# A change to a kernel

A Trainium2 kernel in Tile. Each change is traced through the code before it is run; then its result is given, and at the end why.

## The inputs

From the reference program:

~~~python
D_MODEL = 1024
BATCH = 1
SEQ = 1024
DEPTH = 2
N_EVEN = (DEPTH + 1) // 2
N_ODD = DEPTH // 2
ALPHA = (2.0 * DEPTH) ** 0.25
BETA = (8.0 * DEPTH) ** -0.25
LN_EPS = 1e-5
CONV_DIM = D_MODEL // 2
CONV_WIDTH = 31
SGU_DIM = D_MODEL // 2
SGU_GROUPS = 4
SGU_GROUP_DIM = SGU_DIM // SGU_GROUPS
CHUNK = 128
AB_IN = 2 * CONV_DIM + 2 * SGU_DIM
AB_MIX = CONV_DIM + SGU_DIM
RWKV_HEAD = 64
RWKV_HEADS = D_MODEL // RWKV_HEAD
DECAY_LORA = 64
AAA_LORA = 64
GATE_LORA = 128
GN_EPS = 64e-5
FFN_HIDDEN = -(-8 * D_MODEL // (3 * 256)) * 256
kernel_name = 'hybrid_conv_sgu_rwkv7_deepnorm'
~~~

The reference program's inputs, by name, type and shape:

~~~text
x: float32 [1, 1024, 1024]
ab_w_in: float32 [1, 1024, 2048]
ab_b_in: float32 [1, 2048]
conv_w: float32 [1, 31, 1, 512]
conv_b: float32 [1, 512]
conv_norm_g: float32 [1, 512]
conv_norm_b: float32 [1, 512]
sgu_norm_g: float32 [1, 512]
sgu_norm_b: float32 [1, 512]
sgu_w: float32 [1, 4, 128, 128]
sgu_b: float32 [1, 4, 128]
ab_w_out: float32 [1, 1024, 1024]
ab_b_out: float32 [1, 1024]
rwkv_mu: float32 [1, 6, 1024]
rwkv_w_rkv: float32 [1, 3, 1024, 1024]
rwkv_w0: float32 [1, 1024]
rwkv_w_w1: float32 [1, 1024, 64]
rwkv_w_w2: float32 [1, 64, 1024]
rwkv_a0: float32 [1, 1024]
rwkv_a_w1: float32 [1, 1024, 64]
rwkv_a_w2: float32 [1, 64, 1024]
rwkv_g_w1: float32 [1, 1024, 128]
rwkv_g_w2: float32 [1, 128, 1024]
rwkv_k_k: float32 [1, 1024]
rwkv_k_a: float32 [1, 1024]
rwkv_r_k: float32 [1, 16, 64]
rwkv_ln_g: float32 [1, 1024]
rwkv_ln_b: float32 [1, 1024]
rwkv_w_out: float32 [1, 1024, 1024]
ffn_w_in: float32 [2, 1024, 5632]
ffn_w_out: float32 [2, 2816, 1024]
ln_mix_g: float32 [2, 1024]
ln_mix_b: float32 [2, 1024]
ln_ffn_g: float32 [2, 1024]
ln_ffn_b: float32 [2, 1024]
~~~

## The kernel

This version passes the check below. Parts that the changes do not touch are left out, as marked.

~~~python
from contextlib import ExitStack
import itertools
import math
import concourse.bass as bass
import concourse.tile as tile
from concourse import mybir
from concourse.masks import make_identity
F32 = mybir.dt.float32
F32R = mybir.dt.float32r
F16 = mybir.dt.float16
U8 = mybir.dt.uint8
U32 = mybir.dt.uint32
AF = mybir.ActivationFunctionType
ALU = mybir.AluOpType
PSUM = bass.MemoryType.PSUM
DRAM = bass.MemoryType.DRAM
P = 128
D = 1024
T = 1024
KT = 8
TH = 512
HID = 2816
NHT = HID // P
TAPS = 31
ALPHA = 4.0 ** 0.25
LN_EPS = 1e-5
GN_EPS = 64e-5
CDEC = math.exp(-0.5)
NH = 16
COLS = [("b_in", 12), ("conv_w", 2 * TAPS), ("conv_wp", 2 * 32), ("conv_b", 4), ("cn_g", 4), ("cn_b", 4),
        ("mu", 48), ("w0", 8), ("a0", 8), ("k_k", 8), ("k_a", 8), ("r_k", 8),
        ("mix0_g", 8), ("mix0_b", 8), ("ffn0_g", 8), ("ffn0_b", 8), ("mix1_g", 8), ("mix1_b", 8)]
COFF = {}
_o = 0
for _n, _c in COLS:
    COFF[_n] = _o
    _o += _c
NCOLS = _o
ROWS = ["ab_b_out", "mix0_g", "mix0_b", "ffn0_g", "ffn0_b", "mix1_g", "mix1_b", "ffn1_g", "ffn1_b",
        "rln_g", "rln_b"]
HROWS = ["b_v", "sn_g", "sn_b", "sgu_b"]
class Ctx:
    pass
def f(ap):
    return ap.bitcast(F32)
SLOT = 1056
N_ARENA, N_W, N_RAW, N_T = 34, 9, 3, 8
NB_A, NB_B, NB_C = 3, 3, 2
FIRST = 7
LN_A = {3: (0,), 4: (1,), 5: (2,), 6: (3,)}
JP = 4
KEEP = 6
BANKS = "bbbaaacc"
HP = 4
CH = 64
AHEAD = 4
INV = 1
ORDER = "ICIPCEIPDICPIECDICPICICPDICI"
SCAN_EARLY = 32
E_EARLY, E_LOAD, E_TURN, E_PER, E_LN = 2, (175, 153, 140, 29), 33, 1, 1
CONV_DVE = (0, 1)
CONV_PE = (2, 3)
CONV_B = 1
PUMP = dict(dve=5)
TB = 8
def build(tc, xT, xtok, w_ab, w_abv, w_abo, cols, rows, hrows, sguw, f_in, f_out, w_r, w_k, w_v, w_o,
          l_w1, l_a1, l_g1, l_w2, l_a2, l_g2, out, dbg=None):
    nc = tc.nc
    c = Ctx()
    c.tc, c.nc = tc, nc
    c.first_loads = None
    with ExitStack() as es:
        setup(c, es, rows, hrows)
        dram = es.enter_context(tc.tile_pool(name="dram", bufs=1, space=DRAM))
        xres = dram.tile([T, D], F32, name="xres")
        scr = {n: dram.tile([8, P, 8, P], F32, name=f"scr_{n}") for n in ("R", "K", "KN", "KA", "SW")}
        scrv = dram.tile([T, D], F32, name="scr_v")
        scry = dram.tile([T, D], F32, name="scr_y")
        def show(n, tiles):
            if dbg is not None and n in dbg:
                for i, a in enumerate(tiles):
                    nc.sync.dma_start(dbg[n][i * P:(i + 1) * P, :], a)
        res = [dram.tile([T, D], F32, name=f"res{i}") for i in range(2)]
        hscr = dram.tile([NHT, P, T], F32, name="scr_h")
        xc = phase_a(c, xT, xtok, w_ab, w_abv, w_abo, sguw, cols, res[0])
        def masks():
            c.scan = scan_const(c)
        x1 = ffn(c, 0, xc, f_in, f_out, "mix0", "ffn0", res[0], hscr, fp32_out=True, spill=xres, aside=masks)
        if dbg is not None and "b" in dbg:
            nc.sync.dma_start(dbg["b"], xres)
        scan = phase_d(c, scr, scrv, scry, l_g2)
        phase_c(c, x1, scr, scrv, w_r, w_k, w_v, l_w1, l_a1, l_g1, l_w2, l_a2, scan)
        if dbg is not None and "R" in dbg:
            for n in scr:
                nc.sync.dma_start(dbg[n], scr[n])
            nc.sync.dma_start(dbg["V"], scrv)
        xc = phase_e(c, scry, xres, w_o, scan, res[1])
        if dbg is not None and "Y" in dbg:
            nc.sync.dma_start(dbg["Y"], scry)
        ffn(c, 1, xc, f_in, f_out, "mix1", "ffn1", res[1], hscr, final=out)
def setup(c, es, rows, hrows):
    nc, tc = c.nc, c.tc
    const = es.enter_context(tc.tile_pool(name="const", bufs=1))
    c.pool = es.enter_context(tc.tile_pool(name="arena", bufs=1))
    c.psum = es.enter_context(tc.tile_pool(name="psum", bufs=1, space=PSUM))
    c.const = const
    colt = const.tile([P, NCOLS], F32, name="colt")
    c.colt = colt
    c.col = lambda n, i=0: colt[:, COFF[n] + i:COFF[n] + i + 1]
    c.colr = lambda n, i, k: colt[:, COFF[n] + i:COFF[n] + i + k]
    c.row = lambda n: rows[ROWS.index(n):ROWS.index(n) + 1, :]
    c.hrow = lambda n: hrows[HROWS.index(n):HROWS.index(n) + 1, :]
    c.ident = const.tile([P, P], F32, name="ident")
    make_identity(nc, c.ident)
    c.mhalf = const.tile([P, 64], F32, name="mhalf")
    nc.vector.memset(c.mhalf, -0.5)
def big(c, name, dtype=F32, cols=1024):
    t = c.pool.tile([P, SLOT * 4 // mybir.dt.size(dtype)], dtype, name=name, tag="big", bufs=N_ARENA)
    return t[:, 0:cols]
def tmp(c, name, dtype=F32):
    return c.pool.tile([P, 512], dtype, name=name, tag="t", bufs=N_T)
def small(c, shape, name, tag, bufs=4):
    return c.pool.tile(shape, F32, name=name, tag=tag, bufs=bufs)
def bank(c, which, name, shape=None, dtype=F32):
    return c.psum.tile(shape or [P, 512], dtype, name=name, tag="ps" + which,
                       bufs=dict(a=NB_A, b=NB_B, c=NB_C)[which])
def bcast_row(c, row_ap, n, name):
    t = c.pool.tile([P, 1024], F32, name=name, tag="row", bufs=2)
    c.nc.sync.dma_start(t[:, 0:n], row_ap[:, 0:n].to_broadcast([P, n]))
    return t
def raw_load(c, src, n=1024):
    raw = c.pool.tile([P, 1024], F32, name="wraw", tag="wraw", bufs=N_RAW)
    d = c.nc.sync.dma_start(raw[:, 0:n], src)
    if c.first_loads:
        after(c, d, c.first_loads)
    return raw
def load_unit(c, src, arena=False, lo_eng=None):
    nc = c.nc
    raw = raw_load(c, src)
    if arena:
        hi, lo = big(c, "whi", F32R), big(c, "wlo", F32R)
    else:
        hi = c.pool.tile([P, 1024], F32R, name="whi", tag="w", bufs=N_W)
        lo = c.pool.tile([P, 1024], F32R, name="wlo", tag="w", bufs=N_W)
    nc.scalar.copy(hi, raw)
    (lo_eng or nc.vector).tensor_tensor(lo, raw, f(hi), op=ALU.subtract)
    return hi, lo
def split(c, hi, lo, src, on_act=True, eng=None):
    nc = c.nc
    if on_act:
        nc.scalar.copy(hi, src)
    else:
        nc.vector.tensor_copy(hi, src)
    return (eng or nc.vector).tensor_tensor(lo, src, f(hi), op=ALU.subtract)
def pace(c, ins):
    return after(c, ins, c.last_mm)
def after(c, ins, dep):
    c.tc.add_manual_dep(ins.ins, dep.ins.name, mybir.DependencyInfo(
        mybir.DependencyClass.NoSync, mybir.DependencyReason.SCHED_ONLY), reason="pace")
    return ins
def act_half(c, name):
    r = []
    for q in range(4):
        hi = big(c, f"{name}h", F32R).rearrange("p (k t) -> p k t", k=2)
        lo = big(c, f"{name}l", F32R).rearrange("p (k t) -> p k t", k=2)
        r.append((hi, lo))
    return r
def mm3(c, ps, lhs, rhs, start, stop, ls, rs):
    nc = c.nc
    (ah, al), (bh, bl) = lhs, rhs
    nc.tensor.matmul(ps, ls(ah), rs(bh), start=start, stop=False)
    nc.tensor.matmul(ps, ls(ah), rs(bl), start=False, stop=False)
    c.last_mm = nc.tensor.matmul(ps, ls(al), rs(bh), start=False, stop=stop)
def proj_T(c, ps, unit, xs, m=P):
    for k in range(KT):
        mm3(c, ps, unit, xs[k // 2], k == 0, k == KT - 1, lambda w: w[:, k * m:(k + 1) * m],
            lambda a: a[:, k % 2, 0:TH])
def proj_tok(c, ps, units, xs, t, turn=None):
    for k in range(KT):
        mm3(c, ps, xs[k // 2], units[k // 2], k == 0, k == KT - 1, lambda a: a[:, k % 2, t * P:(t + 1) * P],
            lambda w: w[:, (k % 2) * 512:(k % 2) * 512 + 512])
        if turn:
            turn(k)
def norm_stats(c, n):
    return small(c, [P, n // 512, 6], "bst", f"bst{n // 512}")
def norm(c, dst, src, n, st=None, shift=False):
    nc = c.nc
    if st is None:
        st = norm_stats(c, n)
        for i in range(n // 512):
            nc.vector.bn_stats(st[:, i, :], src[:, i * 512:(i + 1) * 512])
    mv = small(c, [P, 2], "bmv", "bmv")
    nc.vector.bn_aggr(mv, st)
    ve = small(c, [P, 1], "ve", "ve")
    nc.vector.tensor_scalar_add(ve, mv[:, 1:2], LN_EPS)
    r = small(c, [P, 1], "rstd", "rstd")
    c.last_pow = nc.gpsimd.tensor_tensor(r, ve, c.mhalf[:, 0:1], op=ALU.pow)
    if dst is None and not shift:
        return mv[:, 0:1], r
    nb = small(c, [P, 1], "nb", "nb")
    nc.vector.scalar_tensor_tensor(nb, mv[:, 0:1], -1.0, r, op0=ALU.mult, op1=ALU.mult)
    if dst is None:
        return nb, r
    nc.scalar.activation(dst, src, AF.Identity, bias=nb, scale=r)
def ln_to_T(c, acc, tt, gname, dest, norms, fp32_out=False, st=None):
    nc = c.nc
    norm(c, acc, acc, D, st)
    nc.sync.dma_start(norms[tt * P:(tt + 1) * P, :], acc)
    h, col = tt // 4, (tt % 4) * P
    if not fp32_out:
        if tt % 2 == 0:
            for q in range(2):
                dest.x[q][tt // 2] = big(c, "xt").rearrange("p (u k t) -> p u k t", u=2, k=4)
    for q in range(2):
        pt = bank(c, "b", "pt", [P, 4, P])
        for j in range(4):
            nc.tensor.transpose(pt[:, j, :], acc[:, (q * 4 + j) * P:(q * 4 + j + 1) * P], c.ident)
        for j in range(4):
            k = q * 4 + j
            d = dest[h][k // 2][:, k % 2, 1 + col:1 + col + P] if fp32_out else dest.x[q][tt // 2][:, tt % 2, j, :]
            if j % 2 == 0:
                nc.vector.tensor_scalar(d, pt[:, j, :], c.col(gname + "_g", k), c.col(gname + "_b", k),
                                        op0=ALU.mult, op1=ALU.add)
            else:
                nc.scalar.activation(d, pt[:, j, :], AF.Identity, bias=c.col(gname + "_b", k),
                                     scale=c.col(gname + "_g", k))
        if not fp32_out and h == 0 and tt % 2:
            dest.put(c, ("11", "21")[q], tt // 2, dest.x[q][tt // 2])
class Seven:
    def __init__(self):
        self.x, self.B = [[None] * 4, [None] * 4], {}
    def put(self, c, name, u, src):
        if name not in self.B:
            self.B[name] = [tuple(big(c, "xc" + e, F32R).rearrange("p (k t) -> p k t", k=2) for e in "hl")
                            for _ in range(2)]
        s = slice(u % 2 * 256, u % 2 * 256 + 256)
        for e, (hi, lo) in enumerate(self.B[name]):
            v = lambda a: a[:, :, s].rearrange("p k (u t) -> p u k t", u=2)
            split(c, v(hi), v(lo), src[:, :, 2 * e:2 * e + 2, :])
    def combine(self, c):
        sub = lambda d, a, b: c.nc.vector.tensor_tensor(d, a, b, op=ALU.subtract)
        (x11, x12), (x21, x22) = [(x[0:2], x[2:4]) for x in self.x]
        for u in range(2):
            t2 = big(c, "t2").rearrange("p (u k t) -> p u k t", u=2, k=4)
            sub(x11[u], x12[u], x11[u])
            sub(t2, x22[u], x11[u])
            self.put(c, "t2", u, t2)
            sub(x21[u], x21[u], t2)
        for u in range(2):
            self.put(c, "t1", u, x11[u])
        for u in range(2):
            sub(x12[u], x22[u], x12[u])
            self.put(c, "t3", u, x12[u])
        for name, x in (("t4", x21), ("22", x22)):
            for u in range(2):
                self.put(c, name, u, x[u])
def ln_gain(c, x, rows):
    c.nc.gpsimd.tensor_tensor(x, x, rows[0], op=ALU.mult)
    c.nc.gpsimd.tensor_tensor(x, x, rows[1], op=ALU.add)
def ln_rows(c, name):
    return bcast_row(c, c.row(name + "_g"), D, "g_row"), bcast_row(c, c.row(name + "_b"), D, "b_row")
def phase_a(c, xT, xtok, w_ab, w_abv, w_abo, sguw, cols, res):
    nc = c.nc
    xs, loads = [], []
    def load_x(h, qs=range(4)):
        if len(xs) <= h:
            xs.append(act_half(c, "x"))
        for q in qs:
            raw = big(c, "xraw")
            loads.append(nc.sync.dma_start(raw, xT[h, :, q * 1024:(q + 1) * 1024]))
            if len(loads) > 1:
                after(c, loads[-1], loads[-2])
            split(c, xs[h][q][0], xs[h][q][1], raw.rearrange("p (k t) -> p k t", k=2))
    yin = [None] * 4
    consts = {}
    def load_consts():
        ca, cb, cc = big(c, "ca"), big(c, "cb"), big(c, "cc")
        for d, n in ((ca[:, 0:512], "b_v"), (ca[:, 512:], "sn_g"), (cb[:, 0:512], "sn_b"), (cb[:, 512:], "sgu_b")):
            nc.sync.dma_start(d, c.hrow(n).to_broadcast([P, 512]))
            consts[n] = d
        wsT = cc[:, 0:512].rearrange("p (g t) -> p g t", g=4)
        nc.sync.dma_start(wsT, sguw)
        nc.gpsimd.affine_select(wsT, wsT, pattern=[[0, 4], [1, P]], compare_op=ALU.is_ge, fill=0.0, base=0,
                                channel_multiplier=-1)
        consts["wsT"] = wsT
    acc = [None] * 8
    queue, co = {}, []
    def pump(n=None):
        for k, g in list(queue.items()):
            for _ in range(n or PUMP[k]):
                if next(g, "end") == "end":
                    del queue[k]
                    break
    ready = set()
    done = {(j, h): False for j in range(4) for h in range(2)}
    def drain(h):
        while not all(done[j, h] for j in range(4)):
            pump(1)
    def in_proj():
        for j in range(4):
            if j == 0:
# ... lines 302 to 304 left out
                load_x(0, [1, 2, 3])
                nc.sync.dma_start(c.colt, cols)
                load_x(1)
                c.first_loads = loads[FIRST]
            else:
                wv, wg = load_unit(c, w_ab[j]), load_unit(c, w_ab[4 + j])
            for h in range(2):
# ... lines 312 to 318 left out
                if j == h == 0:
                    co.extend([[big(c, "co").rearrange("p (k t) -> p k t", k=2) for _ in range(2)] for _ in range(2)])
                    queue.update(dve=conv_dve())
                    nc.vector.tensor_tensor(same, c.ident[:, 0:32], c.ident[:, 32:64], op=ALU.add)
                    nc.vector.tensor_tensor(same, same, c.ident[:, 64:96], op=ALU.add)
                    nc.vector.tensor_tensor(same, same, c.ident[:, 96:128], op=ALU.add)
                if h == 0:
                    yin[j] = big(c, "yin", cols=30 + T + 2)
                    nc.vector.memset(yin[j][:, 0:30], 0.0)
                    nc.vector.memset(yin[j][:, 30 + T:], 0.0)
# ... lines 329 to 336 left out
    same = c.const.tile([P, 32], F32, name="same")
    Y, Wd = {}, {}
    def shifted(j):
        Y[j] = [big(c, "ysh", cols=1052) for _ in range(4)]
        for g in range(4):
            for s_ in range(4):
                nc.sync.dma_start(Y[j][g][32 * s_:32 * s_ + 32, :], yin[j][32 * g:32 * g + 32, s_:s_ + 1052])
        w = small(c, [P, 32], "wtap", "wtap", 2)
        nc.vector.tensor_copy(w, c.colr("conv_wp", (j - 2) * 32, 32))
        nc.vector.memset(w[96:128, 28:32], 0.0)
        Wd[j] = c.pool.tile([P, 1024], F32, name="wdiag", tag="row", bufs=2)
        nc.vector.tensor_tensor(Wd[j].rearrange("p (b c) -> p b c", c=32), w.unsqueeze(2).to_broadcast([P, 32, 32]),
                                same.unsqueeze(1).to_broadcast([P, 32, 32]), op=ALU.mult)
    def conv_pe(j):
        for h in range(2):
            p = bank(c, "c", "pcv")
            for b in range(TB):
                for g in range(4):
                    c.last_mm = nc.tensor.matmul(
                        p[32 * g:32 * g + 32, :], Wd[j][:, b * P + 32 * g:b * P + 32 * g + 32],
                        Y[j][g][:, h * TH + 4 * b:h * TH + 4 * b + TH], start=b == 0, stop=b == TB - 1,
                        skip_group_check=True)
            nc.scalar.activation(co[h][j // 2][:, j % 2, :], p, AF.Identity, bias=c.col("conv_b", j))
            done[j, h] = True
    def u_proj(j):
        wu = first_u if j == 0 else load_unit(c, w_ab[8 + j])
        for h in range(2):
            pu = bank(c, "a", "pu")
# ... lines 365 to 372 left out
        if j % 2 == 1:
            for h in range(2):
                split(c, yz[h][2 + j // 2][0], yz[h][2 + j // 2][1], u[h][j // 2])
    def v_proj(tt, units, v):
        p = bank(c, "a", "pvv")
        proj_tok(c, p, units, xs[tt // 4], tt % 4)
        v[tt] = tmp(c, "v")
        nc.vector.tensor_tensor(v[tt], p, consts["b_v"], op=ALU.add)
        nc.scalar.activation(v[tt], v[tt], AF.Gelu_apprx_tanh)
        mean, r = norm(c, None, v[tt], 512)
        nc.vector.scalar_tensor_tensor(v[tt], v[tt], mean, consts["sn_g"], op0=ALU.subtract, op1=ALU.mult)
        nc.vector.scalar_tensor_tensor(v[tt], v[tt], r, consts["sn_b"], op0=ALU.mult, op1=ALU.add)
    def v_mix(tt, v):
        h, t = tt // 4, tt % 4
        p = bank(c, "c", "psv", [P, 4, P])
        for g in range(4):
            nc.tensor.matmul(p[:, g, :], v[tt][:, g * P:(g + 1) * P], consts["wsT"][:, g, :], start=True, stop=True)
        for e in range(2):
            nc.vector.tensor_tensor(u[h][e][:, :, t * P:(t + 1) * P], p[:, 2 * e:2 * e + 2, :],
                                    consts["sgu_b"].rearrange("p (g t) -> p g t", g=4)[:, 2 * e:2 * e + 2, :],
                                    op=ALU.add)
    def taps(j, h):
        return (co[h][j // 2][:, j % 2, :], lambda i: yin[j][:, h * TH + i:h * TH + i + TH],
                lambda i: c.col("conv_w", j * TAPS + i), c.col("conv_b", j))
    def conv_dve():
        for j, h in itertools.product(CONV_DVE, range(2)):
            while (j, h) not in ready:
                yield
            o, src, w, b = taps(j, h)
            pace(c, nc.vector.tensor_scalar(o, src(0), w(0), b, op0=ALU.mult, op1=ALU.add))
            for i in range(1, TAPS):
                yield
                pace(c, nc.vector.scalar_tensor_tensor(o, src(i), w(i), o, op0=ALU.mult, op1=ALU.add))
            done[j, h] = True
            yield
    def conv_norm(tt):
        h, t = tt // 4, tt % 4
        pt = bank(c, "b", "ct", [P, 4, P])
        for j in range(4):
            nc.tensor.transpose(pt[:, j, :], co[h][j // 2][:, j % 2, t * P:(t + 1) * P], c.ident)
        nb, r = norm(c, None, pt.rearrange("p j t -> p (j t)"), 512, shift=True)
        for e in range(2):
            nc.scalar.activation(co[h][e][:, :, t * P:(t + 1) * P], pt[:, 2 * e:2 * e + 2, :], AF.Identity, bias=nb,
                                 scale=r)
    def conv_act(tt):
        h, t = tt // 4, tt % 4
        p2 = bank(c, "b", "ct2", [P, 4, P])
        for j in range(4):
            nc.tensor.transpose(p2[:, j, :], co[h][j // 2][:, j % 2, t * P:(t + 1) * P], c.ident)
        ys = tmp(c, "ys").rearrange("p (j t) -> p j t", j=4)
        for j in range(4):
            nc.scalar.activation(ys[:, j, :], p2[:, j, :], AF.Silu, bias=c.col("cn_b", j), scale=c.col("cn_g", j))
        for e in range(2):
            hi, lo = yz[h][e]
            split(c, hi[:, :, t * P:(t + 1) * P], lo[:, :, t * P:(t + 1) * P], ys[:, 2 * e:2 * e + 2, :])
    xc = Seven()
    def ln(tt):
        ln_to_T(c, acc[tt], tt, "mix0", xc, res)
    in_proj()
    load_consts()
    units = [load_unit(c, w_abv[q]) for q in range(4)]
    u = [[big(c, "u").rearrange("p (k t) -> p k t", k=2) for _ in range(2)] for _ in range(2)]
    v = {}
    for tt in range(8):
# ... lines 437 to 455 left out
    for n in range(2):
        nc.sync.dma_start(bo[n], c.row("ab_b_out")[:, n * 512:(n + 1) * 512].to_broadcast([P, 512]))
    units = [load_unit(c, w_abo[q], arena=q >= 4) for q in range(8)]
    def out_proj(tt):
        h, t = tt // 4, tt % 4
        a = acc[tt] = big(c, "acc")
        raw = raw_load(c, xtok[tt * P:(tt + 1) * P, :])
        nc.scalar.activation(a, raw, AF.Copy, scale=ALPHA)
        for n in range(2):
            s = slice(n * 512, (n + 1) * 512)
            nc.gpsimd.tensor_tensor(a[:, s], a[:, s], bo[n], op=ALU.add)
        for n in range(2):
            s = slice(n * 512, (n + 1) * 512)
            p = bank(c, "a", "po")
            for q in range(8):
                mm3(c, p, yz[h][q // 2], units[q], q == 0, q == 7, lambda y: y[:, q % 2, t * P:(t + 1) * P],
                    lambda w: w[:, s])
            nc.vector.tensor_tensor(a[:, s], a[:, s], p, op=ALU.add)
    for tt in range(8):
        out_proj(tt)
        pump()
        if tt == CONV_B:
            drain(1)
            for t in range(4, 8):
                conv_norm(t)
        if tt == CONV_B + 1:
            for t in range(4, 8):
                conv_act(t)
        for t in LN_A.get(tt, ()):
            ln(t)
    for tt in range(4, 8):
        ln(tt)
    return xc
def ffn(c, layer, xc, f_in, f_out, before, lnname, res, hscr, fp32_out=False, final=None, spill=None, aside=None):
    nc = c.nc
    def block(src):
        t_ = c.pool.tile([P, 1024], F32R, name="wb", tag="w", bufs=N_W)
        hi, lo = t_[:, 0:512], t_[:, 512:1024]
        split(c, hi, lo, src)
        return hi, lo
    def prod(ps, w, name, start=False):
        for k in range(4):
            (ah, al), (bh, bl) = w, xc.B[name][k // 2]
            for i, (a_, b_) in enumerate(((ah, bh), (ah, bl), (al, bh))):
                c.last_mm = nc.tensor.matmul(ps, a_[:, k * P:(k + 1) * P], b_[:, k % 2, :],
                                             start=start and k == i == 0, stop=False, skip_group_check=True)
    done = {}
    def first(j, raw):
        keep_ = big(c, "p1")
        p1, sg = keep_[:, 0:512], keep_[:, 512:1024]
        px = bank(c, "a", "px")
        prod(px, block(raw[:, 0:512]), "11", True)
        nc.scalar.copy(p1, px)
        yield
        prod(px, block(raw[:, 512:1024]), "21")
        nc.scalar.activation(sg, px, AF.Silu)
        done[j] = p1, sg
        yield
    def hidden(j):
        raw, rup = raw_load(c, f_in[layer, 2 * j]), raw_load(c, f_in[layer, 2 * j + 1])
        half = None
        if j not in done:
            half = first(j, raw)
            next(half)
        a11, a12, a21, a22 = raw[:, 0:512], raw[:, 512:1024], rup[:, 0:512], rup[:, 512:1024]
        sums = [c.pool.tile([P, 1024], F32, name="sums", tag="row", bufs=2) for _ in range(2)]
        s1, s3, s2, s4 = [t_[:, e * 512:(e + 1) * 512] for t_ in sums for e in range(2)]
# ... lines 523 to 526 left out
        py, pz = bank(c, "b", "py"), bank(c, "c", "pz")
        prod(py, block(s2), "t2", True)
        if half is None:
            p1 = done[j][0]
            u2 = tmp(c, "u2")
            nc.vector.tensor_tensor(u2, py, p1, op=ALU.add)
            prod(pz, block(s1), "t1", True)
            prod(py, block(s3), "t3")
        u3 = tmp(c, "u3")
        if half is not None:
            prod(pz, block(s1), "t1", True)
            next(half)
            p1 = done[j][0]
            u2 = tmp(c, "u2")
            nc.vector.tensor_tensor(u2, py, p1, op=ALU.add)
            prod(py, block(s3), "t3")
        p1, sg = done.pop(j)
        hf = big(c, "hf")
        nc.vector.tensor_tensor(u3, py, p1, op=ALU.add)
        nc.vector.tensor_tensor(u3, pz, u3, op=ALU.add)
        prod(py, block(a22), "t4")
        up = tmp(c, "up")
        nc.vector.tensor_tensor(up, py, p1, op=ALU.add)
        nc.vector.tensor_tensor(hf[:, 0:512], up, sg, op=ALU.mult)
        prod(pz, block(s4), "22")
        nc.vector.tensor_tensor(u2, pz, u2, op=ALU.add)
        nc.scalar.activation(u2, u2, AF.Silu)
        nc.vector.tensor_tensor(hf[:, 512:1024], u3, u2, op=ALU.mult)
        nc.sync.dma_start(hscr[j], hf)
    acc, dest, kept = [None] * 8, [], {}
    def load_hidden(i):
        raw = raw_load(c, hscr[i])
        hi, lo = big(c, "hh", F32R), big(c, "hl", F32R)
        split(c, hi, lo, raw)
        return hi, lo
    def down(n):
        s = slice(n * 512, (n + 1) * 512)
        ps = [None] * 8
        tail = list(range(NHT - KEEP, NHT))
        def mm(tt, i, hs, w):
            if i == 0:
                ps[tt] = bank(c, BANKS[tt], "pd")
            mm3(c, ps[tt], hs, w, i == 0, i == NHT - 1, lambda y: y[:, tt * P:(tt + 1) * P], lambda w_: w_)
            if i == NHT - 1:
                if n == 0:
                    st[tt] = norm_stats(c, D)
                nc.vector.scalar_tensor_tensor(acc[tt][:, s], acc[tt][:, s], ALPHA, ps[tt], op0=ALU.mult, op1=ALU.add)
                nc.vector.bn_stats(st[tt][:, n, :], acc[tt][:, s])
        def load(i):
            hs = kept[i] if i in kept else load_hidden(i)
            if n == 0 and i in tail:
                kept[i] = hs
            return hs, block(raw_load(c, f_out[layer, i][:, s], 512)[:, 0:512])
        for i in range(NHT - KEEP if n else NHT):
            hs, w = load(i)
            if n == i == 0:
                for tt in range(8):
                    acc[tt] = big(c, "acc")
                    nc.sync.dma_start(acc[tt], res[tt * P:(tt + 1) * P, :])
                    ln_gain(c, acc[tt], rows_)
            for tt in range(8):
                mm(tt, i, hs, w)
        if n:
            ops = [load(i) for i in tail]
            for tt in range(8):
                for i, (hs, w) in zip(tail, ops):
                    mm(tt, i, hs, w)
                if final is not None:
                    ln_out(tt)
                elif tt > 1:
                    ln(tt - 2)
            if final is None:
                ln(6)
                ln(7)
    st = [None] * 8
    def ln_out(tt):
        a, rows_ = acc[tt], slice(tt * P, (tt + 1) * P)
        mean, r = norm(c, None, a, D, st[tt])
        if tt < 7:
            nb = small(c, [P, 1], "nb", "nb")
            nc.vector.scalar_tensor_tensor(nb, mean, -1.0, r, op0=ALU.mult, op1=ALU.mult)
        for n in range(2):
            s = slice(n * 512, (n + 1) * 512)
            if n == 0 and tt < 7:
                nc.scalar.activation(a[:, s], a[:, s], AF.Identity, bias=nb, scale=r)
                nc.gpsimd.tensor_tensor(a[:, s], a[:, s], g_row[:, s], op=ALU.mult)
                nc.gpsimd.tensor_tensor(a[:, s], a[:, s], b_row[:, s], op=ALU.add)
            else:
                nc.vector.scalar_tensor_tensor(a[:, s], a[:, s], mean, g_row[:, s], op0=ALU.subtract, op1=ALU.mult)
                nc.vector.scalar_tensor_tensor(a[:, s], a[:, s], r, b_row[:, s], op0=ALU.mult, op1=ALU.add)
            (nc.sync if n else nc.scalar).dma_start(final[rows_, s], a[:, s])
    def ln(tt):
        a = acc[tt]
        if tt % 4 == 0:
            if fp32_out:
                dest.append([big(c, "x1", cols=1056).rearrange("p (k t) -> p k t", k=2) for _ in range(4)])
                for q in range(4):
                    first = dest[-1][q][:, :, 0:1]
                    if tt == 0:
                        nc.vector.memset(first, 0.0)
                    else:
                        nc.vector.tensor_copy(first, dest[0][q][:, :, TH:TH + 1])
            else:
                dest.append(act_half(c, "xf"))
        ln_to_T(c, a, tt, lnname, dest, spill, fp32_out=fp32_out, st=st[tt])
    for j in range(JP):
        for _ in first(j, raw_load(c, f_in[layer, 2 * j])):
            pass
    xc.combine(c)
    for j in range(NHT):
        hidden(j)
        if j == 1 and aside:
            aside()
    rows_ = ln_rows(c, before)
    down(0)
    if final is not None:
        g_row, b_row = ln_rows(c, lnname)
    down(1)
    return dest
def phase_c(c, x1, scr, scrv, w_r, w_k, w_v, l_w1, l_a1, l_g1, l_w2, l_a2, scan):
    nc = c.nc
    sel2 = c.scan.sel2
    ghid = c.ghid = big(c, "ghid")
    def spill(n, k, h, src):
        dst = scr[n][4 * h:4 * h + 4, :, k, :].rearrange("c p t -> p c t")
        nc.sync.dma_start(dst, src.rearrange("p (c t) -> p c t", c=4))
    c.omu = c.const.tile([P, 48], F32, name="omu")
    nc.vector.tensor_scalar(c.omu, c.colr("mu", 0, 48), -1.0, 1.0, op0=ALU.mult, op1=ALU.add)
    jobs = []
    def add(gen, steps):
        jobs.append([gen, steps])
    def step(left=1):
        n = -(-sum(j[1] for j in jobs) // (left + 1))
        for _ in range(n):
            if next(jobs[0][0], "end") == "end":
                assert jobs[0][1] == 1
            jobs[0][1] -= 1
            if not jobs[0][1]:
                jobs.pop(0)
    def flush():
        while jobs:
            step(0)
    def mix(h, i, r):
        for k in range(KT):
            if k % 2 == 0:
                r.append((big(c, "xih", F32R).rearrange("p (k t) -> p k t", k=2),
                          big(c, "xil", F32R).rearrange("p (k t) -> p k t", k=2)))
            x = x1[h][k // 2][:, k % 2, :]
            t_ = tmp(c, "xit")
            nc.scalar.activation(t_, x[:, 0:TH], AF.Copy, scale=c.col("mu", i * 8 + k))
            hi, lo = r[k // 2]
            nc.vector.scalar_tensor_tensor(t_, x[:, 1:1 + TH], c.omu[:, i * 8 + k:i * 8 + k + 1], t_, op0=ALU.mult,
                                           op1=ALU.add)
            split(c, hi[:, k % 2, :], lo[:, k % 2, :], t_)
            if k < KT - 1:
                yield
    def heavy(h, i):
        r = []
        add(mix(h, i, r), KT)
        return r
    def light(h, i, src, m, func, out):
        pair = m == 64
        def steps():
            r = []
            if pair:
                u = c.pool.tile([P, 1024], F32R, name="whl", tag="w", bufs=N_W).rearrange("p (k e m) -> p k e m", k=KT, e=2)
                raw = raw_load(c, src[:, 0:512], 512)[:, 0:512].rearrange("p (k m) -> p k m", k=KT)
                split(c, u[:, :, 0, :], u[:, :, 1, :], raw)
            else:
                u = load_unit(c, src)
            p = bank(c, "b", "pl")
            def mm(k):
                if pair:
                    nc.tensor.matmul(p, u[:, k].rearrange("p e m -> p (e m)"), r[k // 2][0][:, k % 2, 0:TH],
                                     start=k == 0, stop=k == KT - 1, skip_group_check=True)
                    nc.tensor.matmul(p[0:m, :], u[:, k, 0, :], r[k // 2][1][:, k % 2, 0:TH],
                                     start=False, stop=k == KT - 1, skip_group_check=True)
                else:
                    mm3(c, p[0:m, :], u, r[k // 2], k == 0, k == KT - 1, lambda w: w[:, k * m:(k + 1) * m],
                        lambda a: a[:, k % 2, 0:TH])
            for k, _ in enumerate(itertools.chain(mix(h, i, r), (None,))):
                yield
                if k % 2 == 1 and k > 1:
                    mm(k - 3)
                    mm(k - 2)
            mm(KT - 2)
            mm(KT - 1)
            if not pair:
                nc.scalar.activation(out, p, func)
                return
            t_ = tmp(c, "l1")[0:m, :]
            if pair:
                nc.vector.tensor_copy(t_, p[m:, :])
                nc.vector.tensor_tensor(t_, p[0:m, :], t_, op=ALU.add)
                if func is not None:
                    nc.scalar.activation(t_, t_, func)
            else:
                nc.scalar.activation(t_, p[0:m, :], func)
            split(c, out[0][0:m], out[1], t_)
            if pair:
                nc.vector.tensor_copy(out[0][m:], f(out[0][0:m]))
        add(steps(), KT + 1)
    def unit2(src):
        raw = raw_load(c, src)
        u = c.pool.tile([P, 1024], F32R, name="whl", tag="w", bufs=N_W)
        nc.scalar.copy(u, raw)
        nc.vector.tensor_tensor(u[64:], raw[64:], f(u[64:]), op=ALU.subtract)
        return u
    def lora2(u, hid, k):
        p = bank(c, "c", "pl")
        s = slice(k * P, (k + 1) * P)
        nc.tensor.matmul(p, u[:, s], hid[0], start=True, stop=False)
        c.last_mm = nc.tensor.matmul(p, u[0:64, s], hid[1], start=False, stop=True)
        return p
    def low_rank(h):
        hid = []
        for n in range(2):
            t_ = c.pool.tile([P, 1024], F32R, name="hid", tag="row", bufs=2)
            hid.append((t_[:, 0:512], t_[0:64, 512:1024]))
        light(h, 1, l_w1, 64, AF.Tanh, hid[0])
        add(w_steps(h, hid[0]), KT)
        light(h, 4, l_a1, 64, None, hid[1])
        return hid[1]
    def w_steps(h, hw):
        uw = unit2(l_w2)
        for k in range(KT):
            p = lora2(uw, hw, k)
            sw = sp()
            nc.scalar.activation(sw, p, AF.Sigmoid, bias=c.col("w0", k))
            spill("SW", k, h, sw)
            if k < KT - 1:
                yield
    def gate(h):
        light(h, 5, l_g1, P, AF.Sigmoid, ghid[:, h * TH:(h + 1) * TH])
    def do_k(h, ha, xi):
        ua = unit2(l_a2)
        def project(q):
            u = Ctx()
            u.kk = big(c, "kk").rearrange("p (k t) -> p k t", k=2)
            u.aa = big(c, "aa").rearrange("p (k t) -> p k t", k=2)
            pn = bank(c, "b", "pn", [P, 4, 4])
            for e in range(2):
# ... lines 769 to 789 left out
        def normalize(q, u):
            for e in range(2):
# ... lines 792 to 794 left out
                nc.scalar.copy(rx.rearrange("p (t h d) -> p t h d", t=4, h=2),
                               u.rn[:, :, 2 * e:2 * e + 2].unsqueeze(3).to_broadcast([P, 4, 2, 64]))
                for t in range(4):
                    nc.tensor.transpose(pb[:, t * P:(t + 1) * P], rx[:, t * P:(t + 1) * P], c.ident)
# ... lines 799 to 805 left out
        for q in range(4):
            prev, u = u, project(q)
            if prev:
                normalize(q - 1, prev)
        return lambda: normalize(3, u)
    def do_r(h, xi, rest=None):
        for k in range(KT):
            p = bank(c, "a", "pr")
            proj_T(c, p, load_unit(c, w_r[k]), xi)
            r = sp()
            nc.scalar.copy(r, p)
            spill("R", k, h, r)
            if rest and k == 0:
                rest()
            step(KT - 1 - k)
    def do_v(h, xi, rest=None, turn=None):
        for n in range(2):
            units = [load_unit(c, w_v[n, q]) for q in range(4)]
            for t in range(4):
# ... lines 825 to 828 left out
                tt = h * 4 + t
                nc.sync.dma_start(scrv[tt * P:(tt + 1) * P, n * 512:(n + 1) * 512], v)
                if rest and n == t == 0:
                    rest()
                step(7 - n * 4 - t)
# ... lines 834 to 850 left out
    turns = itertools.islice(scan, SCAN_EARLY)
    do_v(1, xv, turn=lambda k: k % 2 and next(turns, None))
def level_view(ap, m, second):
    v = ap.rearrange("p h (b e m) -> p h b e m", e=2, m=m)
    return v[:, :, :, 1 if second else 0, :]
def scan_const(c):
    nc, const = c.nc, c.const
    s = Ctx()
    s.sel2 = const.tile([P, 2], F32, name="sel2")
# ... lines 860 to 864 left out
    s.ident16 = const.tile([P, P], F16, name="ident16")
    nc.vector.tensor_copy(s.ident16, c.ident)
    s.rst = const.tile([P, HP, CH], F32, name="rst")
    nc.vector.memset(s.rst, 1.0)
    nc.vector.memset(s.rst[:, :, 0:1], 0.0)
    s.mA = const.tile([P, HP, 2, CH], U8, name="mA")
    mtmp = tmp(c, "mtmp")
    for i in range(2):
# ... lines 873 to 876 left out
        for e in range(2):
            r = slice(e * 64, e * 64 + 64)
            nc.gpsimd.tensor_copy(s.mA[r, :, i, :], ta[r, r].unsqueeze(1).to_broadcast([64, HP, CH]))
    s.mT, s.mTT = {}, {}
    m = 1
    while m < CH // 2:
        nb = P // (2 * m)
        for which in (0, 1):
            t_ = mtmp[:, 0:P]
            nc.gpsimd.memset(t_, 1.0)
            v = t_.rearrange("p (b e m) -> p b e m", e=2, m=m)
            lo_, hi_ = (-m, 2 * m - 1) if which == 0 else (0, m - 1)
            nc.gpsimd.affine_select(v, v, pattern=[[-2 * m, nb], [0, 2], [0, m]], compare_op=ALU.is_ge,
                                    fill=0.0, base=lo_, channel_multiplier=1)
# ... lines 891 to 893 left out
            d = const.tile([P, HP, 64], U8, name=f"mk{m}_{which}")
            nc.gpsimd.tensor_copy(d.rearrange("p h (b m) -> p h b m", m=m),
                                  v[:, :, which, :].unsqueeze(1).to_broadcast([P, HP, nb, m]))
            (s.mTT if which else s.mT)[m] = d
        m *= 2
    return s
class Ring:
    def __init__(self, c, name, n, count, dtype=F32):
        self.bufs, self.i = [], 0
        per = SLOT * 4 // mybir.dt.size(dtype) // n
        while len(self.bufs) < count:
            t = big(c, name, dtype, cols=per * n)
            for k in range(min(per, count - len(self.bufs))):
                self.bufs.append(t[:, k * n:(k + 1) * n])
    def __call__(self):
        r = self.bufs[self.i % len(self.bufs)]
        self.i += 1
        return r
def phase_d(c, scr, scrv, scry, l_g2):
    nc, tc, sc = c.nc, c.tc, c.scan
    NG = NH // 2 // HP
    W = HP * CH
    NA = INV + 2
    PAIRS = [(k, e) for k in range(HP) for e in range(2)]
    A4 = lambda a: a.rearrange("p (k t) -> p k t", k=HP)
    flat = lambda a: a.rearrange("p a b -> p (a b)")
    half = [slice(0, 64), slice(64, 128)]
    ghid, R1 = c.ghid, {}
    def rings(plan, n, dtype=F32):
        pool, at = Ring(c, plan[0][0], n, sum(k for _, k in plan), dtype).bufs, 0
        for name, k in plan:
            r = Ring.__new__(Ring)
            r.bufs, r.i = pool[at:at + k], 0
            at += k
            R1[name] = r
    rings([("ra", INV + 3), ("bk", 2), ("bktm", NA), ("UV", INV + 3), ("AT", 2 * NA)], 2 * W)
# ... lines 930 to 942 left out
    S = [None] * NG
    fresh = [True]
    def keep(ins):
        if fresh[0]:
            pace(c, ins)
        fresh[0] = False
        c.last_mm = ins
    def mm(*a, **k):
        keep(nc.tensor.matmul(*a, **k))
    def tr(*a):
        keep(nc.tensor.transpose(*a))
    def load(n, ch, g):
        u = Ctx()
        u.n, u.ch, u.g = n, ch, g
        ks = slice(g * HP, (g + 1) * HP)
        at = slice(ch % 2 * CH, ch % 2 * CH + CH)
        src = lambda nm, r=slice(0, P): scr[nm][ch // 2, r, ks, at]
        u.ld = {}
        t_ = tmp(c, "ld")
        for e, nm in enumerate(("SW", "KN")):
            u.ld[nm] = A4(t_[:, e * W:(e + 1) * W])
            nc.sync.dma_start(u.ld[nm], src(nm))
        u.xk = tmp(c, "ld").rearrange("p (k x t) -> p k x t", k=HP, x=2)
        for e in range(2):
            for x, nm in ((e, "K"), (1 - e, "KA")):
                nc.sync.dma_start(u.xk[half[e], :, x, :], src(nm, half[e]))
        u.ld["R"] = A4(R1["R"]())
        nc.sync.dma_start(u.ld["R"], src("R"))
        us[n] = u
    def load_v(u):
        src = scrv[u.ch * CH:(u.ch + 1) * CH, u.g * 2 * W:(u.g + 1) * 2 * W].rearrange(
            "t (k e j) -> t e k j", k=HP, e=2)
        u.UV = R1["UV"]().rearrange("p (e k j) -> p e k j", e=2, k=HP)
        u.V = A4(R1["V"]())
        for e in range(2):
            nc.sync.dma_start(u.UV[half[e], e], src[:, e])
            nc.sync.dma_start(u.V[half[e]], src[:, e])
# ... lines 980 to 1015 left out
        ps = [bank(c, "c", "pA", [P, HP, P]) for _ in range(2)]
# ... lines 1017 to 1050 left out
    def inverse(u):
        L, Tm, Tt = u.L, u.Tm, u.Tt
        v4 = lambda a, m: a.rearrange("p h (b m) -> p h b m", m=m)
        for m in (2, 4, 8, 16, 32):
            G = A4(R1["G"]())
# ... lines 1056 to 1078 left out
            yield
    def chain(u, nxt):
        g, ch = u.g, u.ch
        A, S0 = u.AT, S[g]
        begun = set()
        def add(name, p, l, r):
            mm(p, l, r, start=name not in begun, stop=False, skip_group_check=True)
            begun.add(name)
        def put(name, p, k, e, l, r):
            mm(p[half[e], k, :], l, r, start=(name, e) not in begun, stop=False, skip_group_check=True)
            begun.add((name, e))
# ... lines 1090 to 1109 left out
        py = A4(bank(c, "a", "py")[:, 0:W])
# ... lines 1111 to 1162 left out
    def through(gen):
        for _ in gen:
            pass
    def store(u):
        dst = scry[u.ch * CH:(u.ch + 1) * CH, u.g * 2 * W:(u.g + 1) * 2 * W].rearrange(
            "t (k e j) -> t e k j", k=HP, e=2)
        for e in range(2):
            nc.sync.dma_start(dst[:, e], u.y[half[e]])
    def by_half(name):
        t_ = c.pool.tile([P, 1024], F32, name="hrow", tag="row", bufs=2)[:, 0:512].rearrange(
            "p (g k j) -> p g k j", g=NG, k=HP)
        src = c.row(name).rearrange("o (g k e j) -> o g k e j", g=NG, k=HP, e=2)
        for e in range(2):
            for g in range(NG):
                nc.sync.dma_start(t_[half[e], g], src[:, g, :, e, :].to_broadcast([64, HP, 64]))
        return t_
# ... lines 1179 to 1183 left out
    for i in range(-INV - 1, len(seq)):
# ... lines 1185 to 1201 left out
        if i == 0:
            g2 = c.pool.tile([P, 1024], F32, name="g2", tag="w", bufs=N_W)
# ... lines 1204 to 1215 left out
def phase_e(c, scry, xres, w_o, scan, res):
    nc = c.nc
    acc, xc, ys, st = [None] * 8, Seven(), [None] * 8, [None] * 8
    def last_unit():
        raw, r = raw_load(c, w_o[0, 3]), ([], [])
        for e in range(2):
            src = raw[:, e * 512:(e + 1) * 512]
            for lst, nm in zip(r, ("hi", "lo")):
                lst.append(tmp(c, "wq" + nm, F32R))
            split(c, r[0][e], r[1][e], src)
        return r
# ... lines 1227 to 1230 left out
        acc[tt] = big(c, "acc")
        nc.sync.dma_start(acc[tt], xres[tt * P:(tt + 1) * P, :])
        ln_gain(c, acc[tt], rows_)
        st[tt] = norm_stats(c, D)
# ... lines 1235 to 1242 left out
    def mmh(tt, n, b):
        p = bank(c, b, "po")
        for k in range(KT):
            mm3(c, p, ys[tt], units[n][k // 2], k == 0, k == KT - 1, lambda y_: y_[:, k, :],
                lambda w: w[k % 2] if isinstance(w, list) else w[:, (k % 2) * 512:(k % 2) * 512 + 512])
            yield
        an = acc[tt][:, n * 512:(n + 1) * 512]
        nc.vector.scalar_tensor_tensor(an, an, ALPHA, p, op0=ALU.mult, op1=ALU.add)
        nc.vector.bn_stats(st[tt][:, n, :], an)
    def ln(tt):
        ln_to_T(c, acc[tt], tt, "mix1", xc, res, st=st[tt])
    def early():
        for tt in range(E_EARLY):
            if tt == 0:
                yield from get_y(tt, "c")
            if tt + 1 < E_EARLY:
                yield from get_y(tt + 1, "c")
            yield from mmh(tt, 0, "c")
    def through(gen):
        for _ in gen:
            pass
    total = 32 * sum(ORDER.count(s) for s in "CIP") - SCAN_EARLY
    rows_ = [big(c, "g_row"), c.pool.tile([P, 1024], F32, name="b_row", tag="w", bufs=N_W)]
# ... lines 1266 to 1283 left out
        for tt in range(4 * h, 4 * h + 4):
# ... lines 1285 to 1291 left out
        for tt in range(4 * h, 4 * h + 4):
# ... lines 1293 to 1295 left out
        for tt in range(4 * h + 4 - E_LN, 4 * h + 4):
            ln(tt)
    return xc
def layout(i):
    import numpy as np
    A = lambda n: np.ascontiguousarray(np.asarray(i[n]))
# ... lines 1302 to 1305 left out
    def stat(w, n):
        return np.ascontiguousarray(w.reshape(KT, P, n, P).transpose(2, 1, 0, 3)).reshape(n, P, KT * P)
    def mov(w):
        return np.ascontiguousarray(w.reshape(4, 2, P, 512).transpose(0, 2, 1, 3)).reshape(4, P, 1024)
# ... lines 1310 to 1314 left out
    def taps_by_four(w):
        w = np.concatenate([w, w[-1:]]).reshape(TB, 4, 2, 4, 32)
        return w.transpose(1, 4, 2, 0, 3).reshape(P, 2 * TB * 4)
# ... lines 1318 to 1343 left out
    def l1(w):
        m = w.shape[1]
        t_ = w.reshape(KT, P, m).transpose(1, 0, 2).reshape(P, KT * m)
        return np.ascontiguousarray(np.concatenate([t_] * (1024 // (KT * m)), axis=1))
# ... lines 1348 to 1352 left out
def kernel(**inputs):
# ... lines 1354 to 1358 left out
    for n, a in layout(inputs).items():
        arrays[f"in_{n}_dram"] = a
        args[n] = nc.dram_tensor(f"in_{n}_dram", a.shape, mybir.dt.from_np(a.dtype), kind="ExternalInput").ap()
    args["out"] = nc.dram_tensor("out_0_dram", (T, D), F32, kind="ExternalOutput").ap()
# ... lines 1363 to 1367 left out
~~~

## The check

Each version is built for the chip and then run in the instruction-level simulator with its race detector on. The run must end, and the outputs must be finite and agree with the reference within bounds. A version can fail by a data race, a semaphore race, a deadlock, NaN or inf, wrong values, a read of memory that it has not written, or a refusal by the build. The simulator fills memory that was never written with NaN and refuses most reads of bytes that still belong to an earlier tile. Tile gives a tile its slot at its first write; tiles of one tag take their slots in the order in which the code first writes them, while other ready work may be reordered; a deadlock over slots is found when the kernel is built. The race detector takes semaphore waits and drains, with what follows from them, as order. Queue order serves between TensorE's matmuls and transposes, except in the row-tile case below; on another engine it does not order a compute instruction's write after an earlier compute instruction's read, whatever the distance. It also counts as data races, when nothing orders them, two engines on one PSUM bank and 32-partition quadrant, reads included; two matmuls from different row tiles of one tiling mode into one bank and quadrant; and two Pool instructions in which different Q7 cores both read or both write the same 16 partitions, the cores being counted from each operand's start partition. A wait on an engine's compute instruction covers its earlier compute instructions. Most reads of SBUF or PSUM bytes last written under another tensor's name are refused, padding included.

## Change 1, to the kernel above

~~~diff
--- before.py
+++ after.py
@@ -50,6 +50,7 @@
 LN_A = {3: (0,), 4: (1,), 5: (2,), 6: (3,)}
 JP = 4
 KEEP = 6
+ACC_AT = 4
 BANKS = "bbbaaacc"
 HP = 4
 CH = 64
@@ -124,9 +125,11 @@
 def bank(c, which, name, shape=None, dtype=F32):
     return c.psum.tile(shape or [P, 512], dtype, name=name, tag="ps" + which,
                        bufs=dict(a=NB_A, b=NB_B, c=NB_C)[which])
-def bcast_row(c, row_ap, n, name):
+def bcast_row(c, row_ap, n, name, late=False):
     t = c.pool.tile([P, 1024], F32, name=name, tag="row", bufs=2)
-    c.nc.sync.dma_start(t[:, 0:n], row_ap[:, 0:n].to_broadcast([P, n]))
+    d = c.nc.sync.dma_start(t[:, 0:n], row_ap[:, 0:n].to_broadcast([P, n]))
+    if late:
+        pace(c, d)
     return t
 def raw_load(c, src, n=1024):
     raw = c.pool.tile([P, 1024], F32, name="wraw", tag="wraw", bufs=N_RAW)
@@ -257,8 +260,8 @@
 def ln_gain(c, x, rows):
     c.nc.gpsimd.tensor_tensor(x, x, rows[0], op=ALU.mult)
     c.nc.gpsimd.tensor_tensor(x, x, rows[1], op=ALU.add)
-def ln_rows(c, name):
-    return bcast_row(c, c.row(name + "_g"), D, "g_row"), bcast_row(c, c.row(name + "_b"), D, "b_row")
+def ln_rows(c, name, late=False):
+    return [bcast_row(c, c.row(name + e), D, e[1] + "_row", late) for e in ("_g", "_b")]
 def phase_a(c, xT, xtok, w_ab, w_abv, w_abo, sguw, cols, res):
     nc = c.nc
     xs, loads = [], []
@@ -488,10 +491,12 @@
     return xc
 def ffn(c, layer, xc, f_in, f_out, before, lnname, res, hscr, fp32_out=False, final=None, spill=None, aside=None):
     nc = c.nc
-    def block(src):
+    def block(src, late=False):
         t_ = c.pool.tile([P, 1024], F32R, name="wb", tag="w", bufs=N_W)
         hi, lo = t_[:, 0:512], t_[:, 512:1024]
-        split(c, hi, lo, src)
+        last = split(c, hi, lo, src)
+        if late:
+            pace(c, last)
         return hi, lo
     def prod(ps, w, name, start=False):
         for k in range(4):
@@ -552,45 +557,62 @@
         nc.vector.tensor_tensor(u2, pz, u2, op=ALU.add)
         nc.scalar.activation(u2, u2, AF.Silu)
         nc.vector.tensor_tensor(hf[:, 512:1024], u3, u2, op=ALU.mult)
-        nc.sync.dma_start(hscr[j], hf)
-    acc, dest, kept = [None] * 8, [], {}
+        if j < NHT - 2:
+            nc.sync.dma_start(hscr[j], hf)
+        else:
+            fresh[j] = hf
+    acc, dest, kept, fresh = [None] * 8, [], {}, {}
     def load_hidden(i):
-        raw = raw_load(c, hscr[i])
+        raw = fresh.pop(i) if i in fresh else raw_load(c, hscr[i])
         hi, lo = big(c, "hh", F32R), big(c, "hl", F32R)
         split(c, hi, lo, raw)
         return hi, lo
     def down(n):
         s = slice(n * 512, (n + 1) * 512)
         ps = [None] * 8
-        tail = list(range(NHT - KEEP, NHT))
-        def mm(tt, i, hs, w):
-            if i == 0:
+        order = [NHT - 2, NHT - 1] + list(range(NHT - 2))
+        keep_ = order[-KEEP:]
+        if n:
+            order = keep_[-1:] + order[:-KEEP] + keep_[:-1]
+        tail = order[-KEEP + 1:] if n else []
+        def mm(tt, at, hs, w):
+            if at == 0:
                 ps[tt] = bank(c, BANKS[tt], "pd")
-            mm3(c, ps[tt], hs, w, i == 0, i == NHT - 1, lambda y: y[:, tt * P:(tt + 1) * P], lambda w_: w_)
-            if i == NHT - 1:
+            mm3(c, ps[tt], hs, w, at == 0, at == NHT - 1, lambda y: y[:, tt * P:(tt + 1) * P], lambda w_: w_)
+            if at == NHT - 1:
                 if n == 0:
                     st[tt] = norm_stats(c, D)
                 nc.vector.scalar_tensor_tensor(acc[tt][:, s], acc[tt][:, s], ALPHA, ps[tt], op0=ALU.mult, op1=ALU.add)
                 nc.vector.bn_stats(st[tt][:, n, :], acc[tt][:, s])
-        def load(i):
+        def load(at, late=False):
+            i = order[at]
+            if n == 0 and i in fresh:
+                pace(c, nc.sync.dma_start(hscr[i], fresh[i]))
+            w = block(raw_load(c, f_out[layer, i][:, s], 512)[:, 0:512], late)
             hs = kept[i] if i in kept else load_hidden(i)
-            if n == 0 and i in tail:
+            if n == 0 and i in keep_:
                 kept[i] = hs
-            return hs, block(raw_load(c, f_out[layer, i][:, s], 512)[:, 0:512])
-        for i in range(NHT - KEEP if n else NHT):
-            hs, w = load(i)
-            if n == i == 0:
-                for tt in range(8):
-                    acc[tt] = big(c, "acc")
-                    nc.sync.dma_start(acc[tt], res[tt * P:(tt + 1) * P, :])
-                    ln_gain(c, acc[tt], rows_)
+            return hs, w
+        nxt = None
+        for at in range(NHT - len(tail)):
+            hs, w = nxt or load(at)
+            nxt = None
+            if n == 0 and 0 <= at - ACC_AT < 8:
+                tt = at - ACC_AT
+                acc[tt] = big(c, "acc")
+                pace(c, nc.sync.dma_start(acc[tt], res[tt * P:(tt + 1) * P, :]))
+                ln_gain(c, acc[tt], rows_)
+            if n == 0 and final is not None and at == ACC_AT + 9:
+                last_rows.extend(ln_rows(c, lnname, True))
             for tt in range(8):
-                mm(tt, i, hs, w)
+                mm(tt, at, hs, w)
+                if n and at < 2 and tt == 3:
+                    nxt = load(at + 1, True)
         if n:
-            ops = [load(i) for i in tail]
+            ops = [load(NHT - len(tail) + x) for x in range(len(tail))]
             for tt in range(8):
-                for i, (hs, w) in zip(tail, ops):
-                    mm(tt, i, hs, w)
+                for x, (hs, w) in enumerate(ops):
+                    mm(tt, NHT - len(tail) + x, hs, w)
                 if final is not None:
                     ln_out(tt)
                 elif tt > 1:
@@ -598,10 +620,12 @@
             if final is None:
                 ln(6)
                 ln(7)
+    last_rows = []
     st = [None] * 8
     def ln_out(tt):
         a, rows_ = acc[tt], slice(tt * P, (tt + 1) * P)
         mean, r = norm(c, None, a, D, st[tt])
+        g_row, b_row = last_rows
         if tt < 7:
             nb = small(c, [P, 1], "nb", "nb")
             nc.vector.scalar_tensor_tensor(nb, mean, -1.0, r, op0=ALU.mult, op1=ALU.mult)
@@ -639,8 +663,6 @@
             aside()
     rows_ = ln_rows(c, before)
     down(0)
-    if final is not None:
-        g_row, b_row = ln_rows(c, lnname)
     down(1)
     return dest
 def phase_c(c, x1, scr, scrv, w_r, w_k, w_v, l_w1, l_a1, l_g1, l_w2, l_a2, scan):
~~~

### Trace

1. Hunks in order.
 - `ACC_AT = 4` is new.
 - `bcast_row` and `ln_rows` gain `late`, which paces the row DMA (tag "row", 2 slots). `ln_rows` now returns a list.
 - `block` gains `late`, which paces its last subtract (tag "w", 9 slots).
 - `hidden` stores `hscr[j]` only for j below 20. For 20 and 21 it keeps `hf` (tag "big", 34 slots) in `fresh`.
 - `load_hidden` takes its source from `fresh` when present.
 - `down` walks `order`, starts and stops by position `at`, keeps other indices, spreads the `acc` loads over positions 4 to 11, and fetches the last rows at position 13. In n = 1 it prefetches during positions 0 and 1, and its tail has 5 entries.
 - `last_rows` replaces the `g_row, b_row` variables of `ffn`.

2. Names. `e[1] + "_row"` on "_g" and "_b" gives `g_row` and `b_row`, and `c.row(name + e)` gives the same rows as before. `ln_gain` indexes `rows[0]` and `rows[1]`, so a list serves. `fresh` and `last_rows` are assigned in `ffn` before `hidden` or `down` is called. Inside `down`, `rows_` is the variable of `ffn`, set just before `down(0)`. `keep_` is local both in `first` and in `down`. `split` already returns the vector instruction, so `pace(c, last)` has an object with `.ins`.

3. Order for n = 0: `[20, 21] + [0..19]` has 22 entries, and `keep_` is `[14..19]`. For n = 1: `keep_[-1:]` is [19], `order[:-6]` is [20, 21, 0..13] with 16 entries, and `keep_[:-1]` is [14..18]. That makes 1 + 16 + 5 = 22, each index once. `tail = order[-5:]` is [14..18]. The main loop runs at = 0..16 and the tail runs 17..21. Is any hidden tile paired with another's weights? Both come from the same `i = order[at]`, so no.

4. Accumulation flags. `at == 0` starts, and `at == NHT - 1` stops and evacuates. In n = 1 the last tail position is 22 - 5 + 4 = 21, so each of the eight groups closes once. The banks are "bbbaaacc", 3 + 3 + 2 = 8, one group per bank, so no start clears another group's bits. The sum only changes its order.

5. Prefetch in n = 1. At at = 0, after tt = 3, `nxt = load(1, True)`. At at = 1, `hs, w = nxt or load(at)` takes it, `nxt` becomes None, and after tt = 3 `nxt = load(2, True)`. Position 2 takes that and no more are made, so position 3 loads normally. `nxt` is a nonempty tuple, hence true. No position is skipped or loaded twice.

6. Who writes `hscr[20]` and `hscr[21]`? At n = 0, at = 0, `i in fresh` holds, so the store from `fresh[20]` is issued before `load_hidden` pops it; at = 1 does the same for 21. In `down(1)` neither is kept nor fresh, so `raw_load(c, hscr[20])` reads DRAM written in the first pass. Could that read overtake the store? The Trainium skill says that one queue does not order two DMAs and that the completion semaphore is needed. `hscr` is a pool tile, and Tile records that read-after-write and emits the wait. The `pace` edge is not relied on for it.

7. `load_hidden` from `fresh`. `hf` is F32 [P, 1024], fully written by two multiplies over 0:512 and 512:1024, the same bytes that the DRAM round trip would return. ScalarE copies it to `hi` and VectorE subtracts; both operands lie in SBUF from partition 0. The store and the split only read it, and its slot is released after all three.

8. Does the arena hold? `xc.B` has 7 names × 2 × 2 = 28 tiles. During `hidden(21)` the additions are `hf` 20, `p1`, `hf` 21, and a possibly unfinished store of `hf` 19: 32 of 34. `load(0)` then needs 2, making 34 at worst, before any of the 28 is freed. The releases of `p1`, `hf` 19 and the 28 depend only on earlier instructions. `load(1)` may wait for matmuls of `hidden(21)`, which do not need it. The stores of `fresh` are paced on already written matmuls: `hidden(21)`'s last one, then at = 0, tt = 7. The latter needs only `hh`/`hl` of index 20 and its weights. No cycle.

9. Later arena load. First pass: 12 kept + 8 `acc` + a few streamed pairs, about 24 to 26. Second pass in layer 0 adds two groups of 4 for `x1`: 28 plus pairs being freed. This is the same set as before with the tail one shorter.

10. `acc` timing. At at = 4, `acc[0]` is created, its DMA paced on at = 3, tt = 7; at at = 11, `acc[7]`. Its first use is at at = 21, where `acc[tt][:, s]` is scaled and bn_stats runs. All eight exist ten positions earlier, and `ln_gain` on GpSimd touches SBUF only. The pace edge points backward in program order. `res` was written by `ln_to_T` before the ffn.

11. Row slots. `rows_` fills both "row" slots until `ln_gain` of `acc[7]` at at = 11. At at = 13, `last_rows` in the final ffn takes them, paced on at = 12, tt = 7. Nothing between needs a "row" slot, and those gains depend on DMAs paced no later than at = 10. `ln_out` runs only with `final` set, when `last_rows` has two entries. In layer 0 the list stays empty and is not unpacked.

12. Does a late block deadlock? At n = 1, at = 0, the raw takes one of 3 "wraw" slots and its subtract is ordered behind tt = 3's last matmul. The hidden raw takes a second. tt = 3 in bank tag "a" needs only the first pass's evacuation of that bank, which is earlier. Matmuls of at = 0 use the first weight block, already split. "w" use is 2 or 3 of 9, and the tail holds 5 plus streamed ones. The VectorE subtract waits only on DMA and the ScalarE copy, so evacuations of tt = 4..7 cannot be trapped behind it.

13. Are the new edges harmful as synchronisation? They are NoSync, SCHED_ONLY, the kind already placed on VectorE and DMA instructions, so they constrain scheduling only. Memory dependencies still carry their semaphores. At the pass boundary, `down(1)` tt = 0 takes a "b" bank after the VectorE read of `ps[0]`, through the slot release.

14. Weighing. Index sets, flags, slots and lifetimes close. The left-out lines of `hidden` fall before its changed store. The riskiest new access is the second pass's read of `hscr[20]`, closed by `pace(c, nc.sync.dma_start(hscr[i], fresh[i]))` in the first pass with Tile's tracked dependency. The remaining risk is the tight arena at the start of `down(0)`, where every release depends on earlier work. The forecast is a pass.

Verdict before the run: it passes the check (chance of passing: 87 in 100).

### Result

The version passed the check. It also gave the right result on a Trainium2 chip.

## Why change 1 passed

A near version deadlocked:

~~~text
DeadlockException: Deadlock detected!
Tile bst_6567 (needed by I-6569, InstBNStats from kernel.py::586) is waiting for a slot of tag 'bst2' of pool 'arena' (bufs=4); all of that tag's slots are held by bst_6543, bst_6549, bst_6555, bst_6561.
Tile wraw_6940 (needed by I-6941, InstDMACopy from kernel.py::136) is waiting for a slot of tag 'wraw' (without tag= or offset=, a tile's tag is its name) of pool 'arena' (bufs=3); all of that tag's slots are held by wraw_6625, wraw_6660, wraw_6910.
[cut]
~~~

From that version to this one:

~~~diff
--- before.py
+++ after.py
@@ -492,10 +492,10 @@
 def ffn(c, layer, xc, f_in, f_out, before, lnname, res, hscr, fp32_out=False, final=None, spill=None, aside=None):
     nc = c.nc
-    def block(src, behind=None):
+    def block(src, late=False):
         t_ = c.pool.tile([P, 1024], F32R, name="wb", tag="w", bufs=N_W)
         hi, lo = t_[:, 0:512], t_[:, 512:1024]
         last = split(c, hi, lo, src)
-        if behind is not None:
-            after(c, last, behind)
+        if late:
+            pace(c, last)
         return hi, lo
     def prod(ps, w, name, start=False):
@@ -584,16 +584,18 @@
                     st[tt] = norm_stats(c, D)
                 nc.vector.scalar_tensor_tensor(acc[tt][:, s], acc[tt][:, s], ALPHA, ps[tt], op0=ALU.mult, op1=ALU.add)
-                evicted.append(nc.vector.bn_stats(st[tt][:, n, :], acc[tt][:, s]))
-        def load(at):
+                nc.vector.bn_stats(st[tt][:, n, :], acc[tt][:, s])
+        def load(at, late=False):
             i = order[at]
             if n == 0 and i in fresh:
                 pace(c, nc.sync.dma_start(hscr[i], fresh[i]))
-            w = block(raw_load(c, f_out[layer, i][:, s], 512)[:, 0:512], evicted[-1] if n and 0 < at < 3 else None)
+            w = block(raw_load(c, f_out[layer, i][:, s], 512)[:, 0:512], late)
             hs = kept[i] if i in kept else load_hidden(i)
             if n == 0 and i in keep_:
                 kept[i] = hs
             return hs, w
+        nxt = None
         for at in range(NHT - len(tail)):
-            hs, w = load(at)
+            hs, w = nxt or load(at)
+            nxt = None
             if n == 0 and 0 <= at - ACC_AT < 8:
                 tt = at - ACC_AT
@@ -605,4 +607,6 @@
             for tt in range(8):
                 mm(tt, at, hs, w)
+                if n and at < 2 and tt == 3:
+                    nxt = load(at + 1, True)
         if n:
             ops = [load(NHT - len(tail) + x) for x in range(len(tail))]
@@ -617,5 +621,5 @@
                 ln(6)
                 ln(7)
-    evicted, last_rows = [], []
+    last_rows = []
     st = [None] * 8
     def ln_out(tt):
~~~

The easiest place to break is the edge that delays the prefetched weight split in `down(1)`. `norm_stats(c, D)` uses tag `bst2`, and `small` gives it 4 slots, while `down(0)` asks for eight `st[tt]`. Each `st[tt]` is held until the second pass's last position and its `bn_aggr`. The first-pass `bn_stats` of tt = 4..7 must therefore be scheduled after second-pass norms. That is harmless as long as nothing the second pass needs waits for them.

The near version broke this. For n = 1 and at = 1 or 2 it ordered the split behind `evicted[-1]`, the first pass's `bn_stats` of tt = 7. That instruction needs a `bst2` slot freed by second-pass norms, and those need the matmuls fed by this very split. The message shows it: `bst_6567`, for an InstBNStats, waits while four `bst` tiles hold all slots. Likely these are tt = 4 waiting on tt = 0..3. The `wraw` wait is likely its consequence, since unsplit weights keep their raw slots.

Here `pace(c, last)` runs inside `nxt = load(at + 1, True)`, which is called right after the matmuls of tt == 3, so the edge goes to that position's tt = 3 matmul. The bank that matmul needs is freed by the first pass's `scalar_tensor_tensor`, which reads `ps[tt]`. `bn_stats` reads only `acc`, so no `bst2` slot enters the chain. The slot rule comes from the message and the code.

The trace in hindsight. The forecast was right, and step 12 decided it: the late split hangs on a matmul whose bank needs only the first-pass evacuation. The trace never counted `bst2`, 8 tiles on 4 slots, so it did not see the slot wait on which the near version hung and named the arena as the remaining risk.

Step 10 is false: "Its first use is at at = 21". `ln_gain` already reads and writes `acc[7]` at at = 11, and `acc[0]` at at = 4.

Step 12 is false: "The VectorE subtract waits only on DMA and the ScalarE copy". `pace(c, last)` also orders it behind the tt = 3 matmul, as the same step said earlier.

Step 9 overcounts with "28 plus pairs being freed". The `x1` groups are first made in the tail, and the kept pair of index 19 is last used at position 0. That leaves 10 kept + 8 `acc` + 8 `x1`, or 26; the conclusion stands.

Step 8 is incomplete where it says that the at = 0, tt = 7 matmul "needs only" `hh`/`hl` and its weights. It also needs a "c" bank, which is freed by the earlier VectorE reads of `pz` in `hidden`, so still no cycle.

The pass settles the arena doubt of steps 8 and 9 and the `hscr[20]` read of step 6. The trace did not lean on left-out lines for its verdict.

To carry over. When a change adds a scheduling edge to an instruction, check what slots that instruction's own tile waits for, counting tiles held across passes against `bufs`. An edge to a `bn_stats` whose slot is freed only by work that needs the ordered instruction closes a cycle; an edge to a matmul whose bank is freed by earlier work and whose operands do not need that instruction does not.
